# A change to a kernel

A Trainium2 kernel in raw Bass. Each change is traced through the code before it is run; then its result is given, and at the end why.

## The inputs

From the reference program:

~~~python
D_MODEL = 1024
BATCH = 1
SEQ = 256
DEPTH = 1
DEC_BATCH = 1
DEC_SEQ = 2048
PAST_LEN = 256
GRID_W = 64
N_HEADS_A = 8
HEAD_DIM = 64
W_A = N_HEADS_A * HEAD_DIM
W_B = 512
CONV_K = 31
CONV_PAD = CONV_K // 2
WIN_R_MAX = 8
WIN_C = 16
EPS = 1e-6
PROJ_SPLITS = (W_A, 2 * W_A, 3 * W_A, 4 * W_A, 4 * W_A + 2 * W_B, 4 * W_A + 3 * W_B)
D_IN = 4 * W_A + 3 * W_B + 2 * D_MODEL
kernel_name = "gated_natten_conformer_prefix_diffusion"
_drawn_inputs = setup_inputs
def setup_inputs(seed: int = 0) -> dict:
    key = jax.random.key(seed)
    ks = jax.random.split(key, 20)
    n = jax.random.normal
    f32 = jnp.float32
    return {
        "x_prompt": n(ks[0], (BATCH, SEQ, D_MODEL), f32),
        "x_sample": n(ks[1], (DEC_BATCH, DEC_SEQ, D_MODEL), f32),
        "cache_k": n(ks[2], (DEC_BATCH, DEPTH, PAST_LEN, N_HEADS_A, HEAD_DIM), f32),
        "cache_v": n(ks[3], (DEC_BATCH, DEPTH, PAST_LEN, N_HEADS_A, HEAD_DIM), f32),
        "c": n(ks[4], (DEC_BATCH, D_MODEL), f32),
        "c_ctx": n(ks[5], (D_MODEL,), f32),
        "rms_g": 1.0 + 0.1 * n(ks[6], (DEPTH, D_MODEL), f32),
        "w_ada": 0.5 * D_MODEL ** -0.5 * n(ks[7], (DEPTH, D_MODEL, 3 * D_MODEL), f32),
        "b_ada": 0.01 * n(ks[8], (DEPTH, 3 * D_MODEL), f32),
        "w_in": D_MODEL ** -0.5 * n(ks[9], (DEPTH, D_MODEL, D_IN), f32),
        "b_in": 0.01 * n(ks[10], (DEPTH, D_IN), f32),
        "rel_bias": 0.1 * n(ks[11], (DEPTH, N_HEADS_A, 2 * WIN_R_MAX - 1, 2 * WIN_C - 1), f32),
        "dw_w": CONV_K ** -0.5 * n(ks[12], (DEPTH, CONV_K, W_B), f32),
        "dw_b": 0.01 * n(ks[13], (DEPTH, W_B), f32),
        "ln_g": 1.0 + 0.1 * n(ks[14], (DEPTH, W_B), f32),
        "ln_b": 0.01 * n(ks[15], (DEPTH, W_B), f32),
        "w_proj_a": W_A ** -0.5 * n(ks[16], (DEPTH, W_A, D_MODEL), f32),
        "w_proj_b": W_B ** -0.5 * n(ks[17], (DEPTH, W_B, D_MODEL), f32),
        "w_out": D_MODEL ** -0.5 * n(ks[18], (DEPTH, D_MODEL, D_MODEL), f32),
        "final_g": 1.0 + 0.1 * n(ks[19], (D_MODEL,), f32),
    }
def setup_inputs(seed=0):
    import zlib
    import numpy as np
    out = dict(_drawn_inputs(seed))
    spreads = {}
    factors = {'cache_k': 8.0,
     'cache_v': 7.398,
     'b_ada': 4.474,
     'b_in': 6.309,
     'rel_bias': 64.0,
     'dw_b': 8.0,
     'ln_g': 7.644,
     'ln_b': 64.0}
    for name, (base, spread) in spreads.items():
        noise = np.random.default_rng([zlib.crc32(name.encode()), seed]).standard_normal(out[name].shape)
        drawn = base * np.exp(spread * noise) if base else spread * noise
        out[name] = __import__('jax').numpy.asarray(drawn.astype(out[name].dtype))
    for name, factor in factors.items():
        out[name] = (out[name] * factor).astype(out[name].dtype)
    return out
~~~

## The kernel

This version passes the check below. Parts that the changes do not touch are left out, as marked.

~~~python
from contextlib import ExitStack
import numpy as np
import concourse.bass as bass
from concourse import mybir
F32 = mybir.dt.float32
F32R = mybir.dt.float32r
BF16 = mybir.dt.bfloat16
ALU = mybir.AluOpType
ACT = mybir.ActivationFunctionType
AX_X = mybir.AxisListType.X
ds = bass.ds
P = 128
D = 1024
KC = D // P
LAT, CTX = 2048, 256
TOK = LAT + CTX
HEADS, DH = 8, 64
WA = WB = 512
TAPS, PAD = 31, 15
# ... lines 20 to 28 left out
R_BIN, R_DWB, R_LNG, R_LNB, R_RMS, R_BADA, R_C = 0, 44, 48, 52, 56, 64, 88
R_END = R_C + 2 * KC
CHUNKS = [(0, 512), (512, 512), (1024, 512), (1536, 512), (LAT, CTX)]
PREP = [0, 1, 2, 4, 3]
STEPS = [(c, k) for c in PREP for k in range(KC)]
TURNED_BY = list(range(4, 20)) + [21, 23, 24, 26, 28, 30, 31, 32] + list(range(33, 41))
GROUP_A = GROUP_B = None
HT_W = 8
UW = PAD + LAT + PAD + CTX + PAD
# ... lines 38 to 43 stand in the diff
    z = [("z", c + P * i) for c in (ZA0, ZB0) for i in range(4)]
    g = [("g", G0 + P * i) for i in range(16)]
    glu = [(("gate", GB0 + P * i), ("glu", GA0 + P * i)) for i in range(4)]
# ... lines 47 to 51 left out
def unit_list(blocks):
    units = [(blocks[n][0], n, c) for c in PREP[:4] for n in range(3)]
    units += [(blocks[n][0], n, 3) for n in range(3)]
    n = 3
    while n < len(blocks) - 3:
# ... lines 57 to 72 left out
def modulation(nc, io, cst, hT_hi, hT_lo):
# ... lines 74 to 126 left out
    taps_at, at = {}, 0
# ... lines 128 to 150 left out
    io.gate = nc.dram_tensor("gate_rows_dram", (2, D), F32, kind="Internal").ap()
    io.q_hi, io.q_lo = (nc.dram_tensor(f"q_{h}_rows", (WA, TOK), F32, kind="Internal").ap() for h in ("hi", "lo"))
    io.k_hi, io.k_lo = (nc.dram_tensor(f"k_{h}_rows", (WA, KW), F32, kind="Internal").ap() for h in ("hi", "lo"))
    io.mem = mem = nc.sbuf_base - 2 * KC * HT_W * 4 - 4 * D
    used = [0]
    def put(name, shape, dtype=F32, at=None):
        size = int(np.prod(shape[1:])) * 4
        if at is None:
            at = used[0]
            used[0] = (at + size + 31) // 32 * 32
        return nc.alloc_sbuf_tensor_at(name, shape, dtype, offset=mem + at), at
    io.stack = ctx = ExitStack()
    sem = lambda n: ctx.enter_context(nc.semaphore(n))
    h_hi, h_lo, hi_at, lo_at = {}, {}, {}, {}
    for c, (_, w) in enumerate(CHUNKS):
        h_hi[c], hi_at[c] = put(f"h_hi{c}", [P, KC, w], F32R)
        h_lo[c], lo_at[c] = put(f"h_lo{c}", [P, KC, w], F32R)
    w_hi, _ = put("w_hi", [P, 3, KC, P], F32R)
    w_lo, _ = put("w_lo", [P, 3, KC, P], F32R)
    raw, _ = put("w_raw", [P, 2, KC, P])
    ostg, out_at = put("out_stage", [P, 3, 512])
    ohi, _ = put("out_hi", [P, 3, 512], F32R, at=out_at)
    hf, hf_at = put("h_f32", [P, 3, 512])
    olo, _ = put("out_lo", [P, 3, 512], F32R, at=hf_at)
    silu_c, _ = put("silu_c", [P, 2 * KC])
    ssum, _ = put("ssum", [P, 18])
    tmp, _ = put("rms_tmp", [P, 4])
    rstd, _ = put("rstd", [P, 18])
    half, _ = put("minus_half", [P, 4])
    scale1, _ = put("scale1", [P, KC, 2], at=out_at + 1024)
    bias1, _ = put("scale_bias1", [P, KC], at=out_at + 1024 + 64)
    ones, _ = put("ones_col", [P, 1])
    u_buf, u_at = put("glu_out", [P, UW])
    acc, acc_at = put("conv_acc", [P, 2, 776])
    vbias, _ = put("v_bias", [P, WA])
    square = nc.alloc_sbuf_tensor_at("square", [P, D], BF16, offset=mem + u_at + 16384)
    rows, _ = put("param_rows", [P, P], at=out_at)
    c_rows, _ = put("cond_rows", [2 * KC, P], at=out_at + 512)
    taps, _ = put("tap_rows", [P, P], at=out_at + 1536)
# ... lines 190 to 196 stand in the diff
    gacc, _ = put("gate_acc", [P, 2, 256], at=acc_at)
    grow, _ = put("gate_row", [1, 2, 256], at=acc_at + 2048)
    gbias, _ = put("gate_bias", [1, 2, 256], at=acc_at + 4096)
# ... lines 200 to 209 stand in the diff
    half_set, ones_set, sq_done, rms_done, xn_done = sem("half_set"), sem("ones_set"), sem("sq_done"), sem("rms_done"), sem("xn_done")
    tr_done, hf_done, hi_done, lo_done = sem("tr_done"), sem("hf_done"), sem("h_hi_done"), sem("h_lo_done")
    w_in, w_hid, w_lod = [sem("w_in0"), sem("w_in1")], sem("w_hi_done"), sem("w_lo_done")
    mm, ev_act, ev_dve = sem("unit_mm"), sem("evac_act"), sem("evac_dve")
    out_d, conv_d = [sem(f"out_dma{s}") for s in range(3)], [sem("conv_dma0"), sem("conv_dma1")]
    u_pad, tap_done = sem("u_pad"), sem("tap_done")
    gacc_done, gmm_done, grow_done, grow_out = sem("gate_acc_done"), sem("gate_mm"), sem("gate_row_done"), sem("gate_row_out")
    gchain = sem("gate_chain")
    low_d, ck_in, full_done = [sem(f"low_dma{s}") for s in range(3)], sem("ck_in"), sem("k_full")
# ... lines 219 to 231 left out
    def load_w(sp, n):
        if n >= 2:
            sp.wait_ge(w_lod, n - 1)
        col = blocks[n][1]
        sp.dma_start(raw[:, n % 2], io.w_in[:, col:col + P].rearrange("(c p) n -> p c n", p=P)).then_inc(w_in[n % 2], 16)
# ... lines 237 to 244 stand in the diff
                sp.dma_start(wada[i][:, h], io.w_ada[:, col:col + 256].rearrange("(c p) n -> p c n", p=P)
                             ).then_inc(ada_in[i], 16)
        def load_gate(g):
# ... lines 248 to 252 left out
            sp.dma_start(wgate[:], io.w_ada[:, col:col + 256].rearrange("(c p) n -> p c n", p=P)).then_inc(gate_in, 16)
            sp.dma_start(gbias[:, g % 2], io.b_ada[col:col + 256].unsqueeze(0)).then_inc(gb_in[g % 2], 16)
        def store_gate(g):
            sp.wait_ge(grow_done, g + 1)
            sp.dma_start(io.gate[:, 256 * g:256 * g + 256].unsqueeze(0), grow[:]).then_inc(grow_out, 16)
        for r, a in ((0, io.c_ctx), (KC, io.c)):
# ... lines 259 to 270 stand in the diff
        pad3 = table_pad[:].rearrange("h (r c) -> h r c", c=BW_C)
        sp.dma_start(pad3[:, 4:19, 8:39], io.rel_bias).then_inc(tab_in, 16)
# ... lines 273 to 278 stand in the diff
            sp.dma_start(io.table[:, c], table_pad[:, QC - 1 - c:QC - 1 - c + ST]).then_inc(tab_out, 16)
        load_w(sp, 4)
        sp.wait_ge(tr_done, 16)
        load_x(4)
        for u, (kind, n, c) in enumerate(units):
            if u in stores:
                s = slot_of[u]
                wait_evicted(sp, u)
                if kind in split_kinds:
                    row = blocks[n][1] - (Q0 if kind == "q" else K0)
                    at, w = (TOK, CTX) if kind == "ck" else CHUNKS[c]
# ... lines 290 to 312 left out
            if (n, c) == (2, 3):
                sp.wait_ge(tr_done, len(STEPS))
                load_gate(0)
                sp.dma_start(vbias[:], io.b_in[V0:V0 + WA].partition_broadcast(P)).then_inc(vb_in, 16)
# ... lines 317 to 325 left out
            for b, w in conv_stores.get(u, ()):
                j = 3 * b + w
                sp.wait_ge(tap_done, TAPS * (j + 1))
# ... lines 329 to 346 left out
    def za_stored(sp):
        for s in range(3):
            sp.wait_ge(out_d[s], za_out[s])
    def front_pool(pool):
# ... lines 351 to 360 stand in the diff
            pool.tensor_scalar(tmp[:, 0:w], ssum[:, t], 1.0 / D, EPS, ALU.mult, ALU.add).then_inc(rms_done, 1)
            pool.wait_ge(rms_done, 2 * j + 1)
            pool.tensor_tensor(rstd[:, t], tmp[:, 0:w], half[:, 0:w], ALU.pow).then_inc(rms_done, 1)
    def front_act(act, first_exponents):
        for r, a, n in ((R_BIN, io.b_in, 44), (R_DWB, io.dw_b, 4), (R_LNG, io.ln_g, 4), (R_LNB, io.ln_b, 4),
                        (R_RMS, io.rms_g, 8), (R_BADA, io.b_ada, 24)):
            act.dma_start(rows[r:r + n, :], a.rearrange("(r p) -> r p", p=P)).then_inc(rows_in, 16)
# ... lines 368 to 377 stand in the diff
                               accum_out=ssum[:, 4 * c + t:4 * c + t + 1]).then_inc(sq_done, 1)
                sq[0] += 1
        def high(n):
# ... lines 381 to 384 left out
            act.activation(w_hi[:, n % 3], raw[:, n % 2], ACT.Copy, scale=scale).then_inc(w_hid, 1)
        def modulate(s):
            c, k = STEPS[s]
            w, g = CHUNKS[c][1], 0 if c == 4 else 1
            if s < KC and s % 2 == 0:
                act.wait_ge(mod_done, 3 * (s // 2) + 3)
            act.wait_ge(tr_done, s + 1)
            if s >= 3:
                act.wait_ge(lo_done, s - 2)
            act.activation(hf[:, s % 3, 0:w], psX[:, s % 3, 0:w], ACT.Identity,
                           bias=cst.shift[:, k, g:g + 1], scale=cst.scale[:, k, g:g + 1]).then_inc(hf_done, 1)
        def evict(u):
# ... lines 397 to 400 left out
            w = CTX if kind in ("sk", "ck") else CHUNKS[c][1]
            func = {"z": ACT.Silu, "g": ACT.Sigmoid, "gate": ACT.Sigmoid}.get(kind, ACT.Identity)
            act.wait_ge(mm, u + 1)
            if kind == "gate":
# ... lines 405 to 410 left out
                act.activation(hf[:, i % 3, 0:w], ps[:, u % 4, 0:w], func, bias=bias_of(kind, col)).then_inc(ev_act, 1)
# ... lines 412 to 415 left out
            src = ps[:, u % 4, 0:w]
            if kind == "ck":
                act.activation(ohi[:, s, 0:w], src, ACT.Copy).then_inc(ev_act, 1)
            elif kind == "sk":
                act.activation(ostg[:, s, 0:w], src, ACT.Copy).then_inc(ev_act, 1)
            elif kind == "q" and c < 4:
                act.activation(grouped(ohi[:, s]), tile_order(src), func, bias=bias_of(kind, col)).then_inc(ev_act, 1)
            elif kind in ("q", "k"):
                if kind == "k" and c == 4:
                    act.activation(ostg[:, s, CTX:2 * CTX], src, func, bias=bias_of(kind, col)).then_inc(full_done, 1)
# ... lines 426 to 442 stand in the diff
            if i == 8:
                squares(2)
            if i == 15:
                squares(4)
            if i == 18:
                squares(3)
# ... lines 449 to 452 left out
        for u in range(12, len(units)):
            if u == len(units) - 2:
                first_exponents()
            evict(u)
            for n in done_after.get(u, ()):
# ... lines 458 to 471 stand in the diff
        dve.tensor_copy(cst.taps[:], ps_taps).then_inc(cols_out, 1)
# ... lines 473 to 482 stand in the diff
            dve.wait_ge(w_hid, n + 1)
            scale = -DH ** -0.5 if blocks[n][0] == "q" else 1.0
            dve.scalar_tensor_tensor(w_lo[:, n % 3], raw[:, n % 2], scale, w_hi[:, n % 3].bitcast(F32), ALU.mult,
                                     ALU.subtract).then_inc(w_lod, 1)
        def coefficients(i):
            dve.wait_ge(ada_mm, i + 1)
            if i == 0:
                dve.wait_ge(cols_out, 4)
            k = slice(2 * i, 2 * i + 2)
            wide = lambda a: a.unsqueeze(2).to_broadcast([P, 2, 2])
            dve.tensor_tensor(scale1[:, k], ps_ada[i % 2][:, 1], wide(bias1[:, k]), ALU.add
                              ).then_inc(mod_done, 1)
            dve.tensor_tensor(cst.shift[:, k], ps_ada[i % 2][:, 0],
                              wide(cst.cols[:, R_BADA + 2 * i:R_BADA + 2 * i + 2]), ALU.add).then_inc(mod_done, 1)
            dve.wait_ge(mod_done, 3 * i + 1)
            dve.tensor_tensor(cst.scale[:, k], scale1[:, k], wide(cst.cols[:, R_RMS + 2 * i:R_RMS + 2 * i + 2]),
                              ALU.mult).then_inc(mod_done, 1)
        def split(s):
            c, k = STEPS[s]
            w = CHUNKS[c][1]
            dve.wait_ge(hf_done, s + 1)
            if c == 4 and k == 0:
                dve.wait_ge(tab_out, 16 * QC)
            dve.tensor_copy(h_hi[c][:, k], hf[:, s % 3, 0:w]).then_inc(hi_done, 1)
            dve.wait_ge(hi_done, s + 1)
# ... lines 508 to 540 stand in the diff
            if g:
                dve.wait_ge(gmm_done, g)
            for kc in range(KC):
                for e in range(2):
                    by = silu_c[:, e * KC + kc:e * KC + kc + 1]
                    if kc == 0:
                        op = dve.tensor_scalar(gacc[:, e], wgate[:, kc], by, None, ALU.mult)
                    else:
                        dve.wait_ge(gchain, 14 * g + 2 * (kc - 1) + e + 1)
                        op = dve.scalar_tensor_tensor(gacc[:, e], wgate[:, kc], by, gacc[:, e], ALU.mult, ALU.add)
                    op.then_inc(gchain if kc < KC - 1 else gacc_done, 1)
        def gate_bias(g):
            dve.wait_ge(gmm_done, g + 1)
            dve.wait_ge(gb_in[g % 2], 16 * (g // 2) + 16)
            if g:
                dve.wait_ge(grow_out, 16 * g)
            dve.tensor_tensor(grow[:], psG[0:1].rearrange("p (e n) -> p e n", e=2),
                              gbias[:, g % 2].unsqueeze(1).to_broadcast([1, 2, 256]), ALU.add).then_inc(grow_done, 1)
        for u in range(12, len(units)):
            kind, n, c = units[u]
            col = blocks[n][1]
            if kind == "v":
                if n == 7 and c == 0:
                    dve.wait_ge(vb_in, 16)
# ... lines 565 to 569 left out
                dve.tensor_tensor(ostg[:, s, 256 * (c % 2):256 * (c % 2) + 256], ps[:, u % 4, 0:256],
                                  vbias[:, vcol], ALU.add).then_inc(ev_dve, 1)
# ... lines 572 to 589 left out
            if kind == "glu":
# ... lines 591 to 593 left out
                if c == 0 and b:
                    dve.wait_ge(tap_done, 3 * TAPS * b)
# ... lines 596 to 599 left out
                dve.scalar_tensor_tensor(u_buf[:, at:at + w], ps[:, u % 4, 0:w], cst.cols[:, col // P:col // P + 1],
                                         hf[:, sigs[u] % 3, 0:w], ALU.add, ALU.mult).then_inc(ev_dve, 1)
# ... lines 602 to 616 left out
            if u in taps_at:
                b, first, count = taps_at[u]
                for i in range(first, first + count):
                    w, k = divmod(i, TAPS)
                    j = 3 * b + w
                    src, dst = u_buf[:, CW * w + k:CW * w + k + CW], acc[:, j % 2, 0:CW]
                    tap = cst.taps[:, 4 * k + b:4 * k + b + 1]
                    if i == 0:
                        dve.wait_ge(ev_dve, on_dve[glu_last[b]])
                    if k == 0:
# ... lines 627 to 630 left out
                        op = dve.tensor_scalar(dst, src, tap, cst.cols[:, R_DWB + b:R_DWB + b + 1], ALU.mult, ALU.add)
                    else:
                        dve.wait_ge(tap_done, TAPS * j + k)
                        op = dve.scalar_tensor_tensor(dst, src, tap, dst, ALU.mult, ALU.add)
                    op.then_inc(tap_done, 1)
    def front_pe(pe, first_scores):
# ... lines 637 to 659 stand in the diff
            if k == 0:
                pe.wait_ge(xn_done, sum(CHUNKS[e][1] // P for e in PREP[:PREP.index(c) + 1]))
            if s >= 3:
                pe.wait_ge(hf_done, s - 2)
            for t in range(CHUNKS[c][1] // P):
                tr = pe.transpose(psX[:, s % 3, P * t:P * t + P], xs[c][:, t, P * k:P * k + P], cst.ident[:])
            tr.then_inc(tr_done, 1)
# ... lines 667 to 672 left out
        def products(u, k):
            kind, n, c = units[u]
            s = n % 3
            first, last = k == 0, k == KC - 1
            if kind == "v":
                e, at = (4, P * c - LAT) if P * c >= LAT else (c // 4, P * (c % 4))
                tok = slice(at, at + P)
                out = ps[:, u % 4, 0:256].rearrange("p (b n) -> p b n", b=2)
                pair = slice(s, s + 2)
                pe.matmul(out, h_hi[e][:, k, tok], w_hi[:, pair, k], start=first, stop=False)
                pe.matmul(out, h_hi[e][:, k, tok], w_lo[:, pair, k], start=False, stop=False)
                op = pe.matmul(out, h_lo[e][:, k, tok], w_hi[:, pair, k], start=False, stop=last)
            else:
                out = ps[:, u % 4, 0:CHUNKS[c][1]]
                pe.matmul(out, w_hi[:, s, k], h_hi[c][:, k], start=first, stop=False)
                pe.matmul(out, w_hi[:, s, k], h_lo[c][:, k], start=False, stop=False)
                op = pe.matmul(out, w_lo[:, s, k], h_hi[c][:, k], start=False, stop=last)
            if last:
                op.then_inc(mm, 1)
        def turn_keys(u):
# ... lines 693 to 697 left out
                pe.wait_ge(full_done, row // P + 1)
            for t in range(2):
# ... lines 700 to 732 stand in the diff
            gates_due[u + 3] = g
        for u in range(12, len(units)):
# ... lines 735 to 742 left out
            if u in gates_due:
# ... lines 744 to 748 left out
                if g:
                    pe.wait_ge(grow_done, g)
# ... lines 751 to 757 stand in the diff
def project(nc, io, cst, hT_hi, hT_lo, group, g, xn):
    return
QR, QC = 8, 16
BANDS = [(0, 12, 0), (4, 16, 1), (12, 16, 1), (20, 12, 2)]
SETS = [(0, 24, 0), (8, 32, 1), (24, 32, 1), (40, 24, 2)]
# ... lines 763 to 779 left out
def window_masks():
# ... lines 781 to 787 left out
    for (kc0, w, ct), b in zip(SETS, range(4)):
        c = QC * b + q % QC
        lo = np.clip(c - WIN_C // 2, 0, GRID - WIN_C)[:, None]
        kc = kc0 + np.arange(w)[None]
        cm[ct, :, :w] = np.where((kc >= lo) & (kc < lo + WIN_C), 0, MASKED)
    return rm, cm
def attend(nc, io, cst):
    ctx = io.stack
    sem = lambda n: ctx.enter_context(nc.semaphore(n))
    used = [0]
    def put(name, shape, dtype=F32):
        at = used[0]
        used[0] = (at + int(np.prod(shape[1:])) * 4 + 31) // 32 * 32
        return nc.alloc_sbuf_tensor_at(name, shape, dtype, offset=io.mem + at)
# ... lines 802 to 811 left out
    io.scores_at = used[0]
# ... lines 813 to 817 left out
    io.attn_end, io.room = 181280, nc.sbuf_top - io.mem
# ... lines 819 to 823 left out
    qk_in, v_in, win_in = [sem("qk_in0"), sem("qk_in1")], [sem("v_in0"), sem("v_in1")], sem("win_in")
    mask_in, z_in, zero_set = sem("mask_in"), [sem("z_in0"), sem("z_in1")], sem("zero_set")
    col_done, tab_done = sem("cols_done"), sem("tables_done")
    s_mm, red, exp_done = sem("scores_mm"), sem("minima"), sem("exp_done")
    tr_done, pt_dve, pt_act, pv_done, z_scaled = (sem("probs_turned"), sem("pt_dve"), sem("pt_act"), sem("pv_done"),
                                                  sem("z_scaled"))
    inv_done, wide_done, y_done, y_out = sem("inv_done"), sem("inv_spread"), sem("y_done"), [sem("y_out0"), sem("y_out1")]
# ... lines 831 to 834 left out
    def keys_of(buf, n, i):
        if i >= LT:
            return None, buf[n % 2][:, LAT:TOK]
        kr0, nr, _ = BANDS[i // 4]
        kc0, w, _ = SETS[i % 4]
# ... lines 840 to 859 left out
        for half in range(0 if BODY[m][1] < LT else 1, 2):
# ... lines 861 to 867 left out
    def wait_copied(pe, user):
        m, half = user
        pe.wait_ge((pt_dve, pt_act)[half], m + 1)
# ... lines 871 to 873 left out
    def y_rows(n, half, part):
        rows = slice(DH * n, DH * n + DH)
        if part == 2:
            return rows, slice(LAT + P * half, LAT + P * half + P), slice(LAT // 2, LAT // 2 + P)
        at = LAT // 2 * part + 512 * half
        return rows, slice(at, at + 512), slice(512 * part, 512 * part + 512)
    def store_y(sp, n, part):
        sp.wait_ge(y_done, PPH * n + Y_PARTS[part][1])
        for half in range(2):
            rows, tok, at = y_rows(n, half, part)
            sp.dma_start(io.ya[rows, tok], y_sb[DH * half:DH * half + DH, n % 2, at]).then_inc(y_out[n % 2], 16)
# ... lines 885 to 889 left out
    io.wait_bank, io.store_last_y, io.wait_y_stored, io.wait_ln_bank = wait_bank, store_last_y, wait_y_stored, wait_ln_bank
# ... lines 891 to 901 left out
    def _(sp):
        def load_qk(n):
            if n >= 2:
                sp.wait_ge(s_mm, TPH * (n - 1))
            u, rows = n % 2, slice(DH * n, DH * n + DH)
# ... lines 907 to 935 left out
        def load_z(n):
            if n >= 2:
                sp.wait_ge(y_done, PPH * (n - 1))
            for half in range(2):
                for part in range(3):
                    rows, tok, at = y_rows(n, half, part)
# ... lines 942 to 973 left out
    def _(pe):
# ... lines 975 to 989 left out
        def turn_probs(m):
# ... lines 991 to 1009 left out
            rest = half_of(1)
# ... lines 1011 to 1020 left out
        def weigh_values(k):
# ... lines 1022 to 1032 left out
            for j in range(max(len(b) for b in both)):
                for e in range(2):
                    if j < len(both[e]):
                        rows, slot, v = both[e][j]
                        last = j == len(both[e]) - 1
# ... lines 1038 to 1054 left out
    def _(dve):
# ... lines 1056 to 1121 left out
    def _(act):
# ... lines 1123 to 1133 left out
        def copy_rest(m):
# ... lines 1135 to 1139 left out
            first = 0 if nb else 1
            act.activation(pT[:, m % 4, 3 + first:6], ps_t[TURN_BANK[m, 1]][:, first:3], ACT.Copy).then_inc(pt_act, 1)
        def spread(k):
# ... lines 1143 to 1145 left out
            act.activation(inv_wide[:, k % 2], inv[:, k % 2].unsqueeze(2).to_broadcast([P, 2, DH]), ACT.Copy).then_inc(wide_done, 1)
# ... lines 1147 to 1160 left out
    def _(pool):
# ... lines 1162 to 1209 left out
XR = 5
# ... lines 1211 to 1214 left out
def tail(nc, io, cst):
    T = Tail()
    ctx = io.stack
    sem = lambda n: ctx.enter_context(nc.semaphore(n))
    size = lambda shape: (int(np.prod(shape[1:])) * 4 + 31) // 32 * 32
    def at(name, shape, where, dtype=F32):
# ... lines 1221 to 1232 left out
    for c, (_, w) in enumerate(MC):
# ... lines 1234 to 1240 left out
    half = at("ln_half", [P, 1], stats + 192)
# ... lines 1242 to 1252 left out
    for h, where in enumerate((X_AT, X_AT + 16384, X_AT + 16384, 32768, 0, 0)):
        kind, dtype = (("hi", F32R), ("lo", F32R), ("raw", F32))[h % 3]
        (wo_hi, wo_lo, wo_raw)[h % 3][h // 3] = at(f"wo{h // 3}_{kind}", [P, KC, 512], where, dtype)
# ... lines 1256 to 1260 left out
    x_t = [at(f"x_out{i}", [P, D], w) for i, w in enumerate((65536, g_at + 4096, g_at + 8192, g_at, g_at + 12288))]
    square = nc.alloc_sbuf_tensor_at("z_square", [P, 512], BF16, offset=io.mem + ln_at + 16384)
    ssum, tot, var, rs = (at(n, s, ln_at + 16384 + 1024 + 160 * i) for i, (n, s) in enumerate((
        ("z_ssum", [P, NTOK, 2]), ("z_total", [P, NTOK]), ("z_var", [P, NTOK]), ("z_rstd", [P, NTOK]))))
    fg, gate_bc = at("final_g", [P, D], F0 + 16384), at("gate_rows", [P, 2, D], F0 + 16384 + 4096)
# ... lines 1266 to 1272 stand in the diff
    n_done, t_back, lin_done, act_done, yb_done, yb_hid, yb_lod = (sem(n) for n in (
        "ln_n", "ln_back", "ln_lin", "ln_act", "yb_done", "yb_hid", "yb_lod"))
    g_in, mm, g_done, m_done, m_hid, m_lod = ([sem(f"g_in{i}") for i in range(3)], sem("proj_mm"), sem("gated"),
                                              sem("m_done"), sem("m_hid"), sem("m_lod"))
    m_out = [sem(f"m_out{i}") for i in range(MR)]
    mo_hid, mo_lod = sem("mo_hid"), sem("mo_lod")
    wo_hid, wo_lod = sem("wo_hid"), sem("wo_lod")
    x_in, const_in, act_pair = [sem(f"xo_in{i}") for i in range(XR)], sem("const_in"), sem("act_pair")
    mm2, sc_done, z_done, sq_done, r_done, fin_done = (sem(n) for n in ("out_mm", "scaled", "z_done", "z_sq", "z_rs", "y_fin"))
    y_out = [sem(f"yo{i}") for i in range(XR)]
# ... lines 1283 to 1298 left out
        src = io.proj[ZB0:ZB0 + WB, 256 * e:256 * e + 256]
        sp.dma_start(zb_pair[e][:], src.rearrange("(b p) t -> p b t", p=P)).then_inc(zb0_in, 16)
    def load_wp(sp):
        for o in range(8):
            for j, src in enumerate((io.w_proj_a, io.w_proj_b)):
                sp.dma_start(wp_raw[:, o, 4 * j:4 * j + 4], src[:, P * o:P * o + P]
                             .rearrange("(k p) n -> p k n", p=P)).then_inc(weights_in[o], 16)
    def load_ya(sp, c):
        col, w = MC[c]
        sp.dma_start(y_raw[c][:, 0:4], io.ya[:, col:col + w].rearrange("(k p) t -> p k t", p=P)).then_inc(rows_in[c], 16)
# ... lines 1309 to 1311 left out
        src = io.conv[:, P * lt:P * lt + P].rearrange("(b p) t -> p b t", p=P)
# ... lines 1313 to 1315 left out
        src = io.proj[ZB0:ZB0 + WB, P * lt:P * lt + P].rearrange("(b p) t -> p b t", p=P)
# ... lines 1317 to 1330 left out
    def load_mo(sp, c):
# ... lines 1332 to 1334 left out
        sp.dma_start(mo_raw[c][:], io.m[:, col:col + w].rearrange("(k p) t -> p k t", p=P)).then_inc(rows_in[c], 16)
    def load_wo(sp, p):
        sp.dma_start(wo_raw[p // 4][:, :, P * (p % 4):P * (p % 4) + P], io.w_out[:, P * p:P * p + P]
                     .rearrange("(k p) n -> p k n", p=P)).then_inc(weights_in[p], 16)
# ... lines 1339 to 1342 left out
    def load_x(sp, p):
        if p >= XR:
            sp.wait_ge(y_out[p % XR], 16 * (p // XR))
        sp.dma_start(x_t[p % XR][:], rows_of(p, True)).then_inc(x_in[p % XR], 16)
    def tail_sync(sp):
# ... lines 1348 to 1354 left out
        for og in range(40):
            c, o = divmod(og, 8)
            s = 2 * o + 1
            if c:
                for i, (lt, _, _) in enumerate(turns(c)):
                    if i >= 2:
                        _, a, b = turns(c)[i - 2]
# ... lines 1362 to 1445 left out
    def tail_pe(pe):
        for n, (c, o, branch) in enumerate(M_UNITS):
# ... lines 1448 to 1452 left out
            if c == 0:
                pe.wait_ge(wp_lod, o + 1)
# ... lines 1455 to 1459 left out
            for k in range(4):
# ... lines 1461 to 1463 left out
                last = pe.matmul(out, wp_lo[:, o, kk], y_hi[c][:, kk], start=False, stop=(k == 3))
            last.then_inc(mm, 1)
# ... lines 1466 to 1471 left out
        for i, (p, h) in enumerate(OUT_UNITS):
# ... lines 1473 to 1486 left out
            for k in range(KC):
# ... lines 1488 to 1491 left out
                last = pe.matmul(out, mo_lo[c][:, k, tok:tok + P], wo_hi[h][:, k], start=False, stop=(k == KC - 1))
            last.then_inc(mm2, 1)
# ... lines 1494 to 1501 left out
    def back(act, lt):
# ... lines 1503 to 1505 left out
        for b in range(4):
            src = ln_bank(lt, True)[:, P * b:P * b + P]
            dst = cv_pair[lt // 2][:, b, P * (lt % 2):P * (lt % 2) + P] if lt < 4 else act_sb[:, lt % 2, b]
            op = act.activation(dst, src, ACT.Identity if lt < 4 else ACT.Silu, bias=cst.cols[:, R_LNB + b:R_LNB + b + 1],
                                scale=cst.cols[:, R_LNG + b:R_LNG + b + 1])
        op.then_inc(lin_done if lt < 4 else act_done, 1)
    def silu_pair(act, e):
        act.wait_ge(lin_done, 2 * e + 2)
        act.activation(cv_pair[e][:], cv_pair[e][:], ACT.Silu).then_inc(act_pair, 1)
    def yb_parts(lt):
        c = TILE_CHUNK[lt]
        if lt < 4:
            return cv_pair[lt // 2][:], c, slice(0, 256)
        tok = P * (lt - first_tile(c))
        return act_sb[:, lt % 2], c, slice(tok, tok + P)
    def yb_high(act, lt):
        src, c, tok = yb_parts(lt)
        act.wait_ge(yb_done, yb_count(lt))
        act.activation(y_hi[c][:, 4:8, tok], src, ACT.Copy).then_inc(yb_hid, 1)
    def ya_high(act, c, j):
# ... lines 1526 to 1535 stand in the diff
        return i // 2 + 2 if i >= 4 and i % 2 == 0 and i // 2 + 2 < NTOK else None
    def mo_part(p):
        t = OUT_TILES[p]
        c = TILE_CHUNK[t]
        return c, slice(P * (t - first_tile(c)), P * (t - first_tile(c)) + P)
    def mo_high(act, p):
        c, tok = mo_part(p)
        act.wait_ge(rows_in[c], 32)
# ... lines 1544 to 1547 left out
        act.activation(mo_hi[c][:, :, tok], mo_raw[c][:, :, tok], ACT.Copy).then_inc(mo_hid, 1)
    WP_AT = [4, 6, 7, 9, 10, 12, 14, 15]
    WO_AT = [3, 5, 6, 7, 10, 12, 13, 14]
    def tail_act(act):
        for n, (c, o, branch) in enumerate(M_UNITS):
# ... lines 1553 to 1555 left out
            if c == 4 and branch:
                act.wait_ge(m_done, 32 + o + 1)
                act.activation(mo_hi[4][:, o], m_raw[:, o % MR], ACT.Copy).then_inc(m_hid, 1)
# ... lines 1559 to 1589 left out
        src, c, tok = yb_parts(lt)
# ... lines 1591 to 1600 left out
        src, c, tok = yb_parts(lt)
# ... lines 1602 to 1607 left out
    def wp_low(dve, o):
        dve.wait_ge(wp_hid, o + 1)
        dve.tensor_tensor(wp_lo[:, o], wp_raw[:, o], wp_hi[:, o].bitcast(F32), ALU.subtract).then_inc(wp_lod, 1)
# ... lines 1611 to 1756 left out
    io.proj = nc.dram_tensor("proj", (D_IN, TOK), F32, kind="Internal").ap()
    io.v = nc.dram_tensor("v_tokens", (TOK, WA), F32, kind="Internal").ap()
    io.conv = nc.dram_tensor("conv", (WB, TOK), F32, kind="Internal").ap()
    io.ya = nc.dram_tensor("ya", (WA, TOK), F32, kind="Internal").ap()
    io.m = nc.dram_tensor("merged", (D, TOK), F32, kind="Internal").ap()
    io.table = nc.dram_tensor("shifted_bias", (HEADS, QC, ST), F32, kind="Internal").ap()
    cst = Arrays()
    with ExitStack() as ctx:
        sb = lambda n, s, d=F32: ctx.enter_context(nc.sbuf_tensor(n, s, d))
        cst.ident = sb("ident", [P, P])
        cst.cols = sb("param_cols", [P, R_C])
        cst.taps = sb("taps", [P, 4 * TAPS])
        cst.qbias = sb("q_bias", [P, 4])
        cst.shift, cst.scale = sb("shift", [P, KC, 2]), sb("scale", [P, KC, 2])
        cst.gate = sb("gate_rows_2", [2, D])
# ... lines 1772 to 1785 left out
    arrays, io = {}, Arrays()
# ... lines 1787 to 1807 left out
~~~

## The check

Each version is built for the chip and then run in the instruction-level simulator with its race detector on. The run must end, and the outputs must be finite and agree with the reference within bounds. A version can fail by a data race, a semaphore race, a deadlock, NaN or inf, wrong values, a read of memory that it has not written, or a refusal by the build. The simulator fills memory that was never written with NaN and refuses most reads of bytes that still belong to an earlier tile.

## Change 1, to the kernel above

~~~diff
--- before.py
+++ after.py
@@ -38,6 +38,7 @@
 OW = LAT + PAD + CTX
 CW = OW // 3
 CONV_QUOTA = 4
+RMS = [(0, 0, 4), (1, 0, 2), (1, 2, 2), (2, 0, 4), (4, 0, 2), (3, 0, 4)]
 def block_list():
     q, k = [("q", Q0 + P * i) for i in range(4)], [("k", K0 + P * i) for i in range(4)]
     v = [("v", V0 + P * i) for i in range(4)]
@@ -190,7 +191,9 @@
     x_at = {0: hi_at[3], 1: lo_at[3], 2: hi_at[3], 4: lo_at[3], 3: u_at}
     xs = {c: put(f"x_rows{c}", [P, CHUNKS[c][1] // P, D], at=x_at[c])[0] for c in PREP}
     wada = [put(f"w_ada{i}", [P, 2, KC, 256], at=a)[0] for i, a in enumerate((hi_at[2], lo_at[2], hi_at[1], lo_at[1]))]
-    ada_row, _ = put("ada_row", [2, 2, 512], at=out_at + 2048)
+    ada_row, _ = put("ada_row", [P, 2, 512], at=out_at + 2048)
+    silu_wide, _ = put("silu_wide", [P, KC, 32], at=u_at)
+    fold, _ = put("fold_rows", [P, 2], at=u_at + 1024)
     table_pad, _ = put("table_pad", [HEADS, BT], at=hi_at[4])
     wgate, _ = put("w_gate", [P, KC, 256], at=u_at)
     ck, _ = put("cache_keys", [P, 2, WA], at=u_at)
@@ -200,10 +203,11 @@
     io.banks = banks = ctx.enter_context(nc.psum_tensor("banks", [P, 8, 512], F32))
     ps, psG, psX = banks[:, 0:4], banks[:, 4], banks[:, 5:8]
     ps_rows, ps_taps, ps_c = psX[:, 0, 0:R_C], psX[:, 1, 0:4 * TAPS], psX[:, 2, 0:2 * KC]
-    ps_sum = [ps[0:2, 3, 0:512], psG[0:2, 0:512]]
+    ps_sum = [ps[:, 3, 0:512], psG[:, 0:512]]
     ps_ada = [a.rearrange("p (h m g) -> p h m g", m=2, g=2) for a in (ps[:, 3, 0:8], psG[:, 0:8])]
     ident_in, rows_in, c_in, x_in = sem("ident_in"), sem("rows_in"), sem("c_in"), [sem(f"x_in{c}") for c in range(5)]
-    ada_in, gate_in, gb_in, vb_in = [sem(f"ada_in{i}") for i in range(4)], sem("gate_in"), [sem("gate_bias_in0"), sem("gate_bias_in1")], sem("vb_in")
+    x_half_in, wide_set = sem("x_half_in"), sem("wide_set")
+    ada_in, gate_in, gb_in, vb_in = [sem(f"weights_in{i}") for i in range(8)], sem("gate_in"), [sem("gate_bias_in0"), sem("gate_bias_in1")], sem("vb_in")
     tab_zero, tab_in, tab_out = sem("tab_zero"), sem("tab_in"), sem("tab_out")
     turned, cols_out, silu_done, ada_mm, mod_done = sem("turned"), sem("cols_out"), sem("silu_done"), sem("ada_turned"), sem("mod_done")
     ada_sum, ada_out = sem("ada_sum"), sem("ada_out")
@@ -237,8 +241,12 @@
     def front_sync(sp, load_first):
         def load_x(c):
             at, w = CHUNKS[c]
-            src = io.x_prompt if c == 4 else io.x_sample[at:at + w]
-            sp.dma_start(xs[c][:], src.rearrange("(t p) d -> p t d", p=P)).then_inc(x_in[c], 16)
+            src = (io.x_prompt if c == 4 else io.x_sample[at:at + w]).rearrange("(t p) d -> p t d", p=P)
+            if c == 1:
+                sp.dma_start(xs[c][:, 0:2], src[:, 0:2]).then_inc(x_half_in, 16)
+                sp.dma_start(xs[c][:, 2:4], src[:, 2:4]).then_inc(x_in[c], 16)
+            else:
+                sp.dma_start(xs[c][:], src).then_inc(x_in[c], 16)
         def load_ada(i):
             for h in range(2):
                 col = h * D + 256 * i
@@ -259,12 +267,12 @@
             sp.dma_start(c_rows[r:r + KC, :], a.rearrange("(r p) -> r p", p=P)).then_inc(c_in, 16)
         sp.dma_start(cst.ident[:], io.ident).then_inc(ident_in, 16)
         load_ada(0)
+        load_x(0)
         load_ada(1)
-        load_x(0)
+        load_w(sp, 0)
         load_ada(2)
-        load_w(sp, 0)
+        load_w(sp, 1)
         load_ada(3)
-        load_w(sp, 1)
         load_w(sp, 2)
         load_x(1)
         sp.wait_ge(tab_zero, 1)
@@ -273,6 +281,7 @@
         load_w(sp, 3)
         sp.wait_ge(tr_done, 8)
         load_x(2)
+        sp.wait_ge(ada_mm, 4)
         load_x(3)
         sp.wait_ge(tab_in, 16)
         for c in range(QC):
@@ -351,10 +360,9 @@
         pool.memset(half[:], -0.5).then_inc(half_set, 1)
         pool.wait_ge(half_set, 1)
         tiles = 0
-        for j, c in enumerate(PREP):
-            w = CHUNKS[c][1] // P
+        for j, (c, first, w) in enumerate(RMS):
             tiles += w
-            t = slice(4 * c, 4 * c + w)
+            t = slice(4 * c + first, 4 * c + first + w)
             pool.wait_ge(sq_done, tiles)
             if j:
                 pool.wait_ge(rms_done, 2 * j)
@@ -368,10 +376,17 @@
         act.dma_start(taps[0:4 * TAPS, :], io.dw_w.rearrange("k (b p) -> (k b) p", p=P)).then_inc(rows_in, 16)
         act.wait_ge(turned, 1)
         act.activation(silu_c[:], ps_c, ACT.Silu).then_inc(silu_done, 1)
+        act.wait_ge(wide_set, 1)
+        act.activation(silu_wide[:, :, 0:2], ps_c.rearrange("p (g k) -> p k g", g=2), ACT.Silu).then_inc(silu_done, 1)
         sq = [0]
-        def squares(c):
-            act.wait_ge(x_in[c], 16)
-            for t in range(CHUNKS[c][1] // P):
+        def row_of(i):
+            act.wait_ge(ada_sum, i + 1)
+            if i >= 2:
+                act.wait_ge(ada_mm, i - 1)
+            act.activation(ada_row[:, i % 2], ps_sum[i % 2], ACT.Copy).then_inc(ada_out, 1)
+        def squares(c, half=None):
+            act.wait_ge(x_half_in if half == 0 else x_in[c], 16)
+            for t in range(CHUNKS[c][1] // P) if half is None else range(2 * half, 2 * half + 2):
                 if sq[0]:
                     act.wait_ge(sq_done, sq[0])
                 act.activation(square[:], xs[c][:, t], ACT.Square,
@@ -426,17 +441,26 @@
                 act.activation(ohi[:, s, 0:w], src, func, bias=bias_of(kind, col)).then_inc(ev_act, 1)
             else:
                 act.activation(ostg[:, s, 0:w], src, func, bias=bias_of(kind, col)).then_inc(ev_act, 1)
+        row_of(0)
         squares(0)
         high(0)
-        for s in range(3):
+        row_of(1)
+        for s in range(4):
             modulate(s)
         high(1)
+        row_of(2)
+        modulate(4)
+        modulate(5)
+        row_of(3)
         high(2)
-        modulate(3)
-        modulate(4)
-        squares(1)
-        s = 5
+        modulate(6)
+        squares(1, 0)
+        modulate(7)
+        squares(1, 1)
+        s = KC
         for i, upto in enumerate(TURNED_BY):
+            if i < KC - 1:
+                continue
             while s < upto:
                 modulate(s)
                 s += 1
@@ -458,14 +482,11 @@
                 if n + 3 < nb:
                     high(n + 3)
     def front_dve(dve):
+        dve.memset(silu_wide[:], 0.0).then_inc(wide_set, 1)
         dve.memset(table_pad[:], 0.0).then_inc(tab_zero, 1)
         dve.memset(ones[:], 1.0).then_inc(ones_set, 1)
-        def row_of(i):
-            dve.wait_ge(ada_sum, i + 1)
-            if i >= 2:
-                dve.wait_ge(ada_mm, i - 1)
-            dve.tensor_copy(ada_row[:, i % 2], ps_sum[i % 2]).then_inc(ada_out, 1)
-        row_of(0)
+        dve.wait_ge(ident_in, 16)
+        dve.tensor_reduce(fold[:], cst.ident[:].rearrange("p (g c) -> p c g", g=4)[:, 0:2], AX_X, ALU.add).then_inc(wide_set, 1)
         dve.wait_ge(turned, 2)
         dve.tensor_copy(cst.cols[:, 0:R_C], ps_rows).then_inc(cols_out, 1)
         dve.wait_ge(turned, 3)
@@ -473,10 +494,10 @@
         dve.wait_ge(cols_out, 2)
         dve.tensor_scalar(cst.qbias[:], cst.cols[:, 0:4], -DH ** -0.5, None, ALU.mult).then_inc(cols_out, 1)
         dve.tensor_scalar(bias1[:], cst.cols[:, R_BADA + KC:R_BADA + 2 * KC], 1.0, None, ALU.add).then_inc(cols_out, 1)
-        def normalize(c):
-            j = PREP.index(c)
+        def normalize(j):
+            c, first, n = RMS[j]
             dve.wait_ge(rms_done, 2 * j + 2)
-            for t in range(CHUNKS[c][1] // P):
+            for t in range(first, first + n):
                 dve.tensor_scalar(xs[c][:, t], xs[c][:, t], rstd[:, 4 * c + t:4 * c + t + 1], None, ALU.mult
                                   ).then_inc(xn_done, 1)
         def low(n):
@@ -508,33 +529,34 @@
             dve.tensor_tensor(h_lo[c][:, k], hf[:, s % 3, 0:w], h_hi[c][:, k].bitcast(F32), ALU.subtract
                               ).then_inc(lo_done, 1)
         coefficients(0)
-        row_of(1)
+        normalize(0)
+        low(0)
         coefficients(1)
-        normalize(0)
-        row_of(2)
+        for s in range(4):
+            split(s)
+        low(1)
         coefficients(2)
-        low(0)
-        for s in range(3):
-            split(s)
-        row_of(3)
-        low(1)
+        split(4)
+        split(5)
+        coefficients(3)
         low(2)
-        split(3)
-        split(4)
-        coefficients(3)
-        s = 5
+        split(6)
+        split(7)
+        normalize(1)
+        normalize(2)
+        s = KC
         for i, upto in enumerate(TURNED_BY):
+            if i < KC - 1:
+                continue
             while s < upto:
                 split(s)
                 s += 1
-            if i == 2:
-                normalize(1)
             if i == 10:
-                normalize(2)
+                normalize(3)
             if i == 16:
                 normalize(4)
             if i == 19:
-                normalize(3)
+                normalize(5)
         pending = []
         def gate_products(g):
             dve.wait_ge(gate_in, 16 * g + 16)
@@ -637,23 +659,23 @@
         pe.wait_ge(ident_in, 16)
         pe.wait_ge(c_in, 32)
         pe.transpose(ps_c, c_rows[:], cst.ident[0:2 * KC, 0:2 * KC]).then_inc(turned, 1)
-        pe.wait_ge(silu_done, 1)
-        sc = silu_c[:].rearrange("p (g k) -> p k g", g=2)
-        def ada_products(i, kcs):
-            if kcs[0] == 0:
-                pe.wait_ge(ada_in[i], 32)
-                if i >= 2:
-                    pe.wait_ge(mod_done, 3 * (i - 1))
-            for kc in kcs:
-                last = pe.matmul(ps_sum[i % 2], sc[:, kc], wada[i][:, :, kc], start=(kc == 0), stop=(kc == KC - 1))
-            if kcs[-1] == KC - 1:
-                last.then_inc(ada_sum, 1)
+        pe.wait_ge(silu_done, 2)
+        pe.wait_ge(wide_set, 2)
+        def ada_products(i):
+            pe.wait_ge(ada_in[i], 32)
+            if i >= 2:
+                pe.wait_ge(mod_done, 3 * (i - 1))
+            for r in range(KC // 4):
+                for g in range(4):
+                    last = pe.matmul(ps_sum[i % 2][32 * g:32 * g + 32], silu_wide[:, 4 * r + g], wada[i][:, :, 4 * r + g],
+                                     start=(r == 0), stop=(r == KC // 4 - 1))
+            last.then_inc(ada_sum, 1)
         def turn_row(i):
             pe.wait_ge(ada_out, i + 1)
             for h in range(2):
                 for m in range(2):
                     at = 256 * h + P * m
-                    last = pe.transpose(ps_ada[i % 2][:, h, m], ada_row[:, i % 2, at:at + P], cst.ident[0:2, 0:2])
+                    last = pe.matmul(ps_ada[i % 2][:, h, m], ada_row[:, i % 2, at:at + P], fold[:], start=True, stop=True)
             last.then_inc(ada_mm, 1)
         def turn(s):
             c, k = STEPS[s]
@@ -700,33 +722,56 @@
                 src = ck[:, t, row:row + P] if kind == "ck" else ostg[:, full_of[n], CTX + P * t:CTX + P * t + P]
                 tr = pe.transpose(ps[:, u % 4, P * t:P * t + P], src, cst.ident[:])
             tr.then_inc(mm, 1)
-        first, rest = range(4), range(4, KC)
-        ada_products(0, range(KC))
-        pe.wait_ge(rows_in, 16 * 7)
-        pe.transpose(ps_rows, rows[0:R_C, :], cst.ident[0:R_C, 0:R_C]).then_inc(turned, 1)
-        pe.transpose(ps_taps, taps[0:4 * TAPS, :], cst.ident[0:4 * TAPS, 0:4 * TAPS]).then_inc(turned, 1)
-        for i in (1, 2, 3):
-            ada_products(i, first)
-            turn_row(i - 1)
-            if i == 3:
-                pe.wait_ge(cols_out, 2)
-                for s in range(3):
-                    turn(s)
-            ada_products(i, rest)
-        s = 3
-        for i, upto in enumerate(TURNED_BY):
-            if i == 1:
-                turn_row(3)
-            while s < upto:
-                turn(s)
-                s += 1
+        def step(i, which):
             pe.wait_ge(lo_done, i + 1)
-            for u in range(3 * (i // KC), 3 * (i // KC) + 3):
-                if i == 0:
+            for u in which:
+                if i < KC:
                     pe.wait_ge(w_lod, units[u][1] + 1)
                 elif i % KC == 0:
                     open_unit(u)
                 products(u, i % KC)
+        ada_products(0)
+        pe.wait_ge(rows_in, 16 * 7)
+        pe.transpose(ps_rows, rows[0:R_C, :], cst.ident[0:R_C, 0:R_C]).then_inc(turned, 1)
+        pe.transpose(ps_taps, taps[0:4 * TAPS, :], cst.ident[0:4 * TAPS, 0:4 * TAPS]).then_inc(turned, 1)
+        turn_row(0)
+        pe.wait_ge(cols_out, 2)
+        ada_products(1)
+        for s in range(3):
+            turn(s)
+        turn_row(1)
+        step(0, [0])
+        turn(3)
+        step(1, [0])
+        turn(4)
+        step(2, [0])
+        turn(5)
+        step(3, [0])
+        ada_products(2)
+        for s in range(4):
+            step(s, [1])
+        turn_row(2)
+        ada_products(3)
+        turn(6)
+        step(4, [0, 1])
+        turn(7)
+        step(5, [0, 1])
+        turn_row(3)
+        for s in range(6):
+            step(s, [2])
+        step(6, [0, 1, 2])
+        step(7, [0, 1])
+        s = KC
+        for i, upto in enumerate(TURNED_BY):
+            if i < KC - 1:
+                continue
+            while s < upto:
+                turn(s)
+                s += 1
+            if i == KC - 1:
+                step(i, [2])
+            else:
+                step(i, range(3 * (i // KC), 3 * (i // KC) + 3))
         pe.wait_ge(lo_done, len(STEPS))
         gates_due = {}
         for u, g in gate_at.items():
@@ -751,7 +796,7 @@
                 pe.matmul(psG[0:1], ones[:], gacc[:].rearrange("p e n -> p (e n)"), start=True, stop=True
                           ).then_inc(gmm_done, 1)
     io.front = (front_sync, front_pool, front_act, front_dve, front_pe)
-    io.za_stored = za_stored
+    io.za_stored, io.weights_in = za_stored, ada_in
     io.front_stored, io.qkv_stored, io.unit_mm, io.units_of_part = (
         front_stored, qkv_stored, mm, [spot(nb - 1, c) + 1 for c in range(4)])
     io.ev_act, io.ev_dve, io.all_units, io.all_act, io.all_dve = ev_act, ev_dve, len(units), n_act, n_dve
@@ -1266,7 +1311,7 @@
     half2 = at("z_half", [P, 1], stats + 224)
     assert stats + 256 <= io.room and 65536 + 4096 <= ln_at
     cv0_in, cv_in, zb0_in, zb_in = sem("cv0_in"), [sem("cv_in0"), sem("cv_in1")], sem("zb0_in"), [sem("zb_in0"), sem("zb_in1")]
-    weights_in, wp_hid, wp_lod = [sem(f"weights_in{o}") for o in range(8)], sem("wp_hid"), sem("wp_lod")
+    weights_in, wp_hid, wp_lod = io.weights_in, sem("wp_hid"), sem("wp_lod")
     rows_in, ya_hid, ya_lod = [sem(f"rows_in{c}") for c in range(5)], sem("ya_hid"), sem("ya_lod")
     half_set, t_in, bn_done, mv_done, rs_done, sh_done = (sem(n) for n in (
         "half_set_t", "ln_t_in", "ln_bn", "ln_mv", "ln_rs", "ln_sh"))
@@ -1526,10 +1571,10 @@
         act.wait_ge(rows_in[c], 16)
         act.activation(y_hi[c][:, 2 * j:2 * j + 2], y_raw[c][:, 2 * j:2 * j + 2], ACT.Copy).then_inc(ya_hid, 1)
     def wp_high(act, o):
-        act.wait_ge(weights_in[o], 32)
+        act.wait_ge(weights_in[o], 32 + (32 if o < 4 else 0))
         act.activation(wp_hi[:, o], wp_raw[:, o], ACT.Copy).then_inc(wp_hid, 1)
     def wo_high(act, p):
-        act.wait_ge(weights_in[p], 48)
+        act.wait_ge(weights_in[p], 48 + (32 if p < 4 else 0))
         col = slice(P * (p % 4), P * (p % 4) + P)
         act.activation(wo_hi[p // 4][:, :, col], wo_raw[p // 4][:, :, col], ACT.Copy).then_inc(wo_hid, 1)
     def tile_at(i):
~~~

### Trace

1. Hunks in order.
- `RMS`: six (chunk, first tile, count) entries.
- `ada_row` becomes [P, 2, 512]. `silu_wide` is placed at u_at and `fold` at u_at+1024.
- `ps_sum` now spans 128 partitions of banks 3 and 4. New semaphores are `x_half_in` and `wide_set`; `ada_in` becomes eight `weights_in`.
- Sync: chunk 1 loads in halves, loads are reordered, and `ada_mm >= 4` precedes `load_x(3)`.
- Pool: loop over `RMS`.
- ACT: second Silu, `row_of` moved here, half `squares`, new prologue.
- DVE: memset, fold reduce, `normalize(j)`, new prologue.
- PE: four-quadrant `ada_products`, fold matmul in `turn_row`, `step`, new prologue.
- Tail: reuses `io.weights_in` with waits raised by 32 for indices below 4.

2. Space. `silu_wide` is 8*32*4 = 1024 bytes, so `fold` at u_at+1024 starts just after it. `ada_row` is 4096 bytes at out_at+2048 and ends at out_at+6144, exactly the end of `out_stage` (3*512*4). `rows` ends at +512, `c_rows` at +1024, `scale1` and `bias1` lie in 1024..1120, and `taps` in 1536..2048. None overlaps.

3. Does the new arithmetic give the same row? Term kc = 4r+g goes to partitions 32g..32g+31, so each quadrant sums two terms. Columns 2..31 of `silu_wide` are zero from the memset; columns 0..1 come from the second Silu, whose "p (g k) -> p k g" view matches the old `sc`. `fold[p, e]` sums ident[p, 32g+e] over g, which is 1 where p % 32 == e. Then `ada_row[...].T @ fold` sums rows 32g+e over g: the full eight-term product, as [P, 2]. The shape fits `ps_ada[i % 2][:, h, m]`.

4. Does `start` in one quadrant wipe another's partial sum? The order is g=0..3 with start, then g=0..3 without. On trn2 the Trainium skill's PSUM page clears written-bits per bank and 32-partition quadrant, so r=1 still adds. Outputs start at 0, 32, 64 and 96, which the TensorE page lists as column-tile positions, with one PSUM bank and 512 columns. All contract over 128 rows, so they are not different row tiles sharing a bank. Every partition of `ps_sum` is written before ACT copies it; nothing unwritten reaches `ada_row`.

5. Are the new operands ready? The DVE memset raises `wide_set` to 1 before ACT's `wait_ge(wide_set, 1)`. The reduce follows `ident_in >= 16` and makes 2, which PE awaits. PE also waits for `silu_done` 2, so both reads of bank 7 finish before turn(2) overwrites it. `cols_out >= 2` stands before turn(0), which protects banks 5 and 6.

6. Can `load_x(3)` overwrite `silu_wide` or `fold`? `xs[3]` starts at u_at. The added `sp.wait_ge(ada_mm, 4)` is reached only by the last matmul of `turn_row(3)`, and matmuls complete in program order, so every reader is done. That line closes it.

7. Rows and their banks. `row_of(2)` waits for `ada_sum` 3 and `ada_mm` 1, so slot 0 of `ada_row` is free. `ada_products(2)` waits for `mod_done` 3, so coefficients(0) has left bank 3; i=3 waits for 6 on bank 4. Each `turn_row` waits for `ada_out` i+1, so it does not write while ACT reads. Units 0, 1 and 2 accumulate in banks 0, 1 and 2. Bank 3 next receives unit 3 at step(8), after lo_done 9, which DVE raises after coefficients(2).

8. Deadlock, first stretch. PE: products(0), turned 2 and 3, turn_row(0), which needs ACT row_of(0). DVE coefficients(0) takes ada_mm 1; ACT squares(0) feeds Pool at tiles 4; normalize(0) gives xn_done 4. ACT high(0) feeds low(0), which releases `load_w(2)`. PE products(1), turns 0..2, turn_row(1) with row_of(1). DVE coefficients(1) gives mod_done 6. step(0,[0]) needs lo_done 1, obtained from modulate(0) at tr_done 1. turn(3) needs hf_done 1, and modulate(3) needs tr_done 4 and lo_done 1. step(3,[0]) needs lo_done 4, which is reachable.

9. Middle. products(2) needs mod_done 3. step(s,[1]) needs w_lod 2: high(1) follows modulate(3), and low(1) follows split(3). row_of(2) gives ada_out 3; turn_row(2) gives ada_mm 3; coefficients(2) gives mod_done 9 for modulate(4). PE then does products(3), turn(6) at hf_done 4, step(4) at lo_done 5, turn(7) at hf_done 5, step(5) at lo_done 6. row_of(3) follows modulate(5), then turn_row(3) gives ada_mm 4.

10. End of the prologue. coefficients(3) gives mod_done 12; high(2) precedes modulate(6), so low(2) gets w_hid 3. squares(1,0) needs `x_half_in`, from `load_x(1)`, issued once w_lod reached 1. split(7) follows modulate(7). PE steps 6 and 7 get lo_done 7 and 8. Loop i=7 has upto 11: turn(8) needs xn_done 8, which normalize(1) and normalize(2) supply, and turn(10) needs hf_done 8. Then step(7,[2]) closes unit 2. Each of units 0..2 sees k = 0..7 once, in order, and mm rises 1, 2, 3. No cycle appears.

11. RMS bookkeeping. Cumulative tiles 4, 6, 8, 12, 14, 18 match ACT's order: chunks 0, 1a, 1b, 2, 4, 3. The loop calls normalize(3) at i=10, (4) at 16 and (5) at 19, chunks 2, 4 and 3 as before. A possible stale half is closed by separate semaphores for the two DMAs.

12. Aliases in h. wada[2] and wada[3] lie under h_hi[1] and h_lo[1], first written by split(8). That needs turn(8), which PE issues after products(3). `ostg` evictions need mm 1, and unit 0's last product stands after turn_row(3), so `ada_row` is no longer in use.

13. Shared weight semaphores. Indices 0..3 hold 32 after the front; wp adds 32 (64 = 32+32), and wo adds 16 (80 = 48+32). Indices 4..7 keep 32 and 48. The net semaphore count falls by two: six added, eight removed. Whether another left-out line waits on `weights_in` cannot be read here.

14. Weighing: no fault follows from the printed lines. The riskiest access is `xs[3]` landing on `silu_wide` and `fold`, closed by `sp.wait_ge(ada_mm, 4)`; the quadrant accumulation comes next and is closed by the per-quadrant clear. The forecast is that the version passes, with the left-out waits and builder acceptance of partition 96 as the remaining doubt.

Verdict before the run: it passes the check (chance of passing: 80 in 100).

### Result

The version passed the check. It also gave the right result on a Trainium2 chip.

## Why change 1 passed

A near version failed with a data race:

~~~text
RaceCondition: Single-core race (core 0)
WRITE(x_rows3_85) without proper synchronization with prior op READ(fold_rows_92) which is PE instruction #119, but this WRITE is only synchronized with PE instructions through #109. The current op is SDMA packets on HWDGE queue of SP (qSPDynamicHW) engines 0,1,2,3,4,5,6,7,8,9,10,11,12,13,14,15 (#20 on engine 0).
Prior Instruction I-1769 :  PE Matmult out=[dt.float32@banks_set+2054:[[4096, 128], [1, 2]]] in=[dt.float32@fold_rows_92_set:[[2, 128], [1, 2]], dt.float32@ada_row_90_set+896:[[1024, 128], [1, 128]]] start_tensor_calc=True stop_tensor_calc=True tile_size=(128, 128) tile_position=(0, 0)  update:S[ada_turned]++1
[cut]
~~~

From that version to this one:

~~~diff
--- before.py
+++ after.py
@@ -282,4 +282,5 @@
         sp.wait_ge(tr_done, 8)
         load_x(2)
+        sp.wait_ge(ada_mm, 4)
         load_x(3)
         sp.wait_ge(tab_in, 16)
~~~

The easiest place to break is the new aliasing at `u_at`. `silu_wide` and `fold` are put there, and `x_rows3` uses the same base (`3: u_at`). It fills 4*1024*4 = 16384 bytes per partition, so it covers `fold` at `u_at + 1024`.

Before `load_x(3)`, sync already waits on `tr_done` 8, which `turn(7)` raises. That covers `silu_wide`, because `ada_products(3)` is issued before `turn(6)`. It does not cover `fold`: PE runs `step(5, [0, 1])`, six matmuls, and then the four of `turn_row(3)` after `turn(7)`.

The near version's message shows this gap. The DMA is ordered with PE only through #109, and the read of `fold_rows_92` is #119, ten later (6 + 4). Its operand offsets, `ada_row` +896 and `banks` +2054, fit the last matmul of `turn_row(3)`, slot 1 and bank 4.

The differing line, `sp.wait_ge(ada_mm, 4)`, waits for that matmul's own increment (`ada_turned`). By the Trainium skill's TensorE page, matmuls complete in program order, so the earlier reads are finished too. The deciding rule, that an overwrite must be ordered after the last read, comes from the message. What the near version would do on a chip is not run.

The trace in hindsight. Step 6 decided it: it named `xs[3]` landing on `silu_wide` and `fold`, and the line that closes it. The near version's message confirms the `fold` half. For `silu_wide`, the older `tr_done` 8 wait already sufficed. The pass settles, for the checker, the builder's acceptance of outputs at partition 96 and the quadrant sums of step 4. It also settles step 13's doubt, which rested on left-out lines that might use `weights_in`. The chip run separately gave the right result.

To carry over. When a change puts new short-lived buffers under a region that a later DMA fills, find the last read of each buffer in the engine's new order, and check that the DMA's wait covers that very instruction and not only earlier ones, as the wait on `turn(7)` alone would for `fold`.
